# A change to a kernel

A Trainium2 kernel in raw Bass. Each change is traced through the code before it is run; then its result is given, and at the end why.

## The inputs

From the reference program:

~~~python
D_MODEL = 1024
BATCH = 1
SEQ = 512
DEPTH = 1
D_MIX = D_MODEL
HEAD_DIM = 64
GDN_HEADS = (D_MIX // 2) // HEAD_DIM
GDN_WIDTH = GDN_HEADS * HEAD_DIM
CONV_K = 4
CHUNK = 64
SWA_Q_HEADS = (D_MIX // 2) // HEAD_DIM
SWA_KV_HEADS = 2
SWA_GROUP = SWA_Q_HEADS // SWA_KV_HEADS
SWA_Q_WIDTH = SWA_Q_HEADS * HEAD_DIM
SWA_KV_WIDTH = SWA_KV_HEADS * HEAD_DIM
WINDOW = 128
BLOCK = 128
ROPE_THETA = 10000.0
N_GROUPS = 4
EXPERTS_PER_GROUP = 8
N_EXPERTS = N_GROUPS * EXPERTS_PER_GROUP
TOP_K = 2
D_EXPERT = D_MODEL // 4
EPS = 1e-6
IN_WIDTHS = (GDN_WIDTH, GDN_WIDTH, GDN_WIDTH, GDN_WIDTH, GDN_HEADS, GDN_HEADS,
             SWA_Q_WIDTH, SWA_KV_WIDTH, SWA_KV_WIDTH)
IN_WIDTH = sum(IN_WIDTHS)
MIX_OUT_WIDTH = GDN_WIDTH + SWA_Q_WIDTH
CTX_LEN = 256
GRID_W = 64
MIX_W = 2 * D_MODEL
SSD_HEADDIM = 64
SSD_W = 3 * MIX_W // 4
SSD_HEADS = SSD_W // SSD_HEADDIM
SSD_GROUPS = 4
SSD_HPG = SSD_HEADS // SSD_GROUPS
SSD_STATE = 128
SSD_CONV = 5
SSD_CHUNK = 128
N_EXPERTS_2 = 32
def setup_inputs(seed=0):
    out = dict(first_inputs(seed))
    for name, value in second_inputs(seed + 1).items():
        if name != "x":
            out[name + "_2"] = value
    return out
def setup_inputs(seed=0):
    import zlib
    import numpy as np
    out = dict(_drawn_inputs(seed))
    spreads = {}
    factors = {'b_ada': 3.31,
     'q_norm': 4.955,
     'k_norm': 5.755,
     'sinks': 64.0,
     'b_group': 8.0,
     'b_router': 7.848,
     'ctx_2': 6.586,
     'c_ctx_2': 5.926,
     'b_mod_2': 3.155,
     'norm1_w_2': 4.957,
     'norm2_w_2': 10.822,
     'conv_b_2': 25.744,
     'd_skip_2': 200.0,
     'ssd_norm_w_2': 17.064,
     'pool_scale_2': 3.242,
     'router_b_2': 16.623,
     'b1_2': 25.157,
     'b2_2': 64.0,
     'final_norm_w_2': 23.489}
    for name, (base, spread) in spreads.items():
        noise = np.random.default_rng([zlib.crc32(name.encode()), seed]).standard_normal(out[name].shape)
        drawn = base * np.exp(spread * noise) if base else spread * noise
        out[name] = jnp.asarray(drawn.astype(out[name].dtype))
    for name, factor in factors.items():
        out[name] = (out[name] * factor).astype(out[name].dtype)
    return out
~~~

## The kernel

This version passes the check below. Parts that the changes do not touch are left out, as marked.

~~~python
from contextlib import ExitStack
import numpy as np
import concourse.bass as bass
from concourse import mybir
F32 = mybir.dt.float32
I32 = mybir.dt.int32
ACT = mybir.ActivationFunctionType
ALU = mybir.AluOpType
AX = mybir.AxisListType
P = 128
D = 1024
T = 512
CTX = 256
KT = D // P
# ... lines 15 to 17 left out
HD = 64
WIN = 128
# ... lines 20 to 24 left out
SSD_H = 24
# ... lines 26 to 28 left out
XT = SSD_W // P
# ... lines 30 to 35 left out
E = 32
FF1 = 256
FF2 = 1024
TOP1 = 2
TOP2 = 4
# ... lines 41 to 43 left out
MAXB = TOP2 * T // P + E - 1 + 1
RING = 4
# ... lines 46 to 51 stand in the diff
        out[name] = (at, width)
        at += width
    return out, at
CONST, CONST_W = columns(
# ... lines 56 to 58 left out
VEC, VEC_W = columns(
# ... lines 60 to 63 left out
ROW, ROW_W = columns(
    [("a_log", GH), ("dt_bias", GH), ("g_out", HD), ("sinks", SH), ("b_rt", 4 + E),
     ("a_log2", DT_C), ("dt_bias2", DT_C), ("b_rt2", E)])
def shape_constants():
    c = np.zeros((P, CONST_W), np.float32)
    def put(name, a):
        at, w = CONST[name]
# ... lines 71 to 89 left out
    first = inside & (kj >= WIN)
# ... lines 91 to 109 left out
    half = HD // 2
# ... lines 111 to 116 left out
class Core:
    def __init__(self, nc, ctx, a):
        self.nc, self.ctx, self.a = nc, ctx, a
        self.cst = self.sb("cst", [P, CONST_W])
        self.vec = self.sb("vec", [P, VEC_W])
# ... lines 122 to 124 left out
        self.ring = self.sb("ring", [P, RING, PIECE])
        self.mod1 = self.sb("mod1", [P, 48])
        self.mod2 = self.sb("mod2", [P, 48, 2])
        self.gain = self.sb("gain", [P, 5, KT])
        self.ps = [ctx.enter_context(nc.psum_tensor(f"bank{i}", [P, 512], F32)) for i in range(8)]
# ... lines 130 to 135 stand in the diff
    def sb(self, name, shape, dt=F32):
        return self.ctx.enter_context(self.nc.sbuf_tensor(name, shape, dt))
    def sem(self, name):
        self.phase_sems.append(self.nc.alloc_semaphore(name))
        return self.phase_sems[-1]
    def end(self):
        self.nc.clear_and_free_semaphores(self.phase_sems)
        self.nc.all_engine_barrier()
        self.phase_sems = []
    def c(self, name, lo=0, hi=None):
        at, w = CONST[name]
        return self.cst[:, at + lo:at + (w if hi is None else hi)]
    def v(self, name, lo=0, hi=None):
        at, w = VEC[name]
        return self.vec[:, at + lo:at + (w if hi is None else hi)]
    def r(self, name, lo=0, hi=None):
        at, w = ROW[name]
        return self.row[:, at + lo:at + (w if hi is None else hi)]
    def send_pieces(self, sp, upto):
        while self.sent < min(upto, len(self.pieces)):
            i = self.sent
            if i >= RING:
                sp.wait_ge(self.used, i - RING + 1)
            src = self.pieces[i]
            w = src.shape[-1]
            dst = self.ring[:, i % RING, 0:KT * w].rearrange("p (k n) -> p k n", k=KT)
            sp.dma_start(dst, src).then_inc(self.loaded[i % RING], 16)
            self.sent += 1
    def piece(self, pe, i):
        pe.wait_ge(self.loaded[i % RING], 16 * (i // RING + 1))
        w = self.pieces[i].shape[-1]
        return self.ring[:, i % RING, 0:KT * w].rearrange("p (k n) -> p k n", k=KT)
    def piece_done(self):
        one = self.c("one")
        self.nc.tensor.matmul(self.ps[7][0:1, 0:1], one, one, start=True, stop=True).then_inc(self.used, 1)
def bc(ap, n):
    return ap.unsqueeze(2).to_broadcast([ap.shape[0], ap.shape[1], n])
def bm(ap, n):
    return ap.unsqueeze(1).to_broadcast([ap.shape[0], n, ap.shape[1]])
def g4(ap, n=4):
    return ap.rearrange("p (h n) -> p h n", h=n)
# ... lines 177 to 237 stand in the diff
                        (k.mod2[:, 8:16, 0], "g1_2"), (k.mod2[:, 32:40, 0], "g2_2"),
                        (k.mod2[:, 8:16, 1], "g1_2"))):
                    dve.scalar_tensor_tensor(k.gain[:, n, :], scale, 1.0, k.v(g), ALU.add, ALU.mult)
    k.end()
def norm_phase(k, name, src, dst, n, gain, shift, load=None, store=None):
    nc = k.nc
    ss = k.ps[0][:, 0:n]
    with ExitStack() as mem:
        r = mem.enter_context(nc.sbuf_tensor(f"{name}_r", [P, n], F32))
        s_sq, s_ss, s_rt, s_sc, s_st, s_ld = (k.sem(f"{name}_{x}") for x in ("squares", "sum", "root", "scaled", "stored", "src"))
        with nc.Block() as block:
            @block.sync
            def _(sp):
                if load is not None:
                    sp.dma_start(src[:], load).then_inc(s_ld, 16)
                if store is not None:
                    for kk in range(KT):
                        sp.wait_ge(s_sc, kk + 1)
                        sp.dma_start(store[kk * P:(kk + 1) * P, :], dst[:, kk, 0:n]).then_inc(s_st, 16)
                    sp.wait_ge(s_st, 16 * KT)
# ... lines 258 to 270 left out
            def _(pe):
                for kk in range(KT):
                    pe.wait_ge(s_sq, kk + 1)
                    last = nc.tensor.matmul(ss, k.c("ones"), dst[:, kk, 0:n], start=kk == 0, stop=kk == KT - 1)
                last.then_inc(s_ss, 1)
            @block.vector
            def _(dve):
                dve.wait_ge(s_rt, 1)
                dve.reciprocal(r[:], r[:])
                dve.drain()
                for kk in range(KT):
                    dve.scalar_tensor_tensor(dst[:, kk, 0:n], src[:, kk, 0:n], gain(kk), r[:], ALU.mult, ALU.mult).then_inc(s_sc, 1)
    k.end()
def project1_phase(k, t, first):
    nc = k.nc
    units = [("conv", m) for m in range(12)] + [("z", i) for i in range(NT)] + \
            [("sq", m) for m in range(4)] + [("sk", g) for g in range(SKV)] + [("vab", i) for i in range(NT)]
    piece_of = {"z": first + 3, "sq": first + 4, "sk": first + 5, "vab": first + 5}
    last_use = {11: True, 15: True, 19: True, 25: True, 3: True, 7: True}
# ... lines 290 to 300 stand in the diff
                    if u >= NB:
                        old = u - NB
                        if units[old][0] == "conv":
                            pe.wait_ge(s_cv, old + 1)
                        else:
                            pe.wait_ge(s_act, old - 12 + 1)
# ... lines 307 to 320 left out
                    last.then_inc(s_mm, 1)
                    if u in last_use:
# ... lines 323 to 328 stand in the diff
                    dve.wait_ge(s_mm, m + 1)
                    if m >= 2:
                        dve.wait_ge(s_silu, m - 1)
# ... lines 332 to 338 left out
                    last.then_inc(s_cv, 1)
            @block.scalar
            def _(act):
                for m in range(12):
                    act.wait_ge(s_cv, m + 1)
                    act.activation(t["qkv"][:, m, :], cv[:, m % 2, :], ACT.Silu).then_inc(s_silu, 1)
# ... lines 345 to 359 left out
def head_norm_phase(k, t):
# ... lines 361 to 363 left out
    with ExitStack() as mem:
        sb = lambda n, s, d=F32: mem.enter_context(nc.sbuf_tensor(n, s, d))
        sq, rt, cos, sin, ang = sb("h_sq", [P, 2, T]), sb("h_rt", [P, 2, T]), sb("h_cos", [P, T]), sb("h_sin", [P, T]), sb("h_ang", [P, T])
        pos, turn, t1 = sb("h_pos", [P, T], I32), sb("h_turn", [P, T]), sb("h_t1", [P, T])
        s_pos, s_sq, s_ss, s_rt, s_nm, s_rot, s_ang, s_trig, s_fin, s_rin = (
            k.sem(f"h_{n}") for n in ("pos", "sq", "ss", "root", "normed", "rotated", "angle", "trig", "free", "root_in"))
        with nc.Block() as block:
            @block.sync
            def _(sp):
                sp.dma_start(pos[:], k.a["pos"].to_broadcast([P, T])).then_inc(s_pos, 16)
            @block.scalar
            def _(act):
# ... lines 376 to 380 left out
                for m, (x, kind) in enumerate(tiles):
# ... lines 382 to 388 left out
                    act.activation(rt[:, m % 2, :], k.ps[m % 2][:, :], ACT.Sqrt,
                                   scale=1.0 if kind[0] == "l" else 1.0 / HD, bias=k.c("eps")).then_inc(s_rt, 1)
            @block.tensor
            def _(pe):
# ... lines 393 to 397 left out
                for m in range(8, len(tiles)):
                    pe.wait_ge(s_nm, m + 1)
                    if m >= 10:
                        pe.wait_ge(s_fin, m - 9)
# ... lines 402 to 408 stand in the diff
                dve.wait_ge(s_pos, 16)
                dve.tensor_copy(turn[:], pos[:])
                dve.drain()
                dve.tensor_scalar(ang[:], turn[:], k.c("freq"), None, ALU.mult)
                dve.drain()
# ... lines 414 to 422 stand in the diff
                    dve.scalar_tensor_tensor(t1[:], turn[:], -c2, t1[:], ALU.mult, ALU.add)
                    dve.drain()
                    dve.scalar_tensor_tensor(t1[:], turn[:], -c3, t1[:], ALU.mult, ALU.add)
# ... lines 426 to 450 left out
        sb = lambda n, s: mem.enter_context(nc.sbuf_tensor(n, s, F32))
# ... lines 452 to 517 left out
                        dve.tensor_copy(Tm[:, w], bm(k.c("ident"), 4))
# ... lines 519 to 597 left out
        sb = lambda n, s: mem.enter_context(nc.sbuf_tensor(n, s, F32))
# ... lines 599 to 605 left out
            def _(pool):
                for c in range(NT):
                    if c >= 1:
                        pool.wait_ge(s["smm"], c)
                    pool.tensor_tensor(H8(kd[:]), H8(t["kvt"][:, 0, c, :]), bc(t["dec"][:, 1, c, :], HD), ALU.mult).then_inc(s["kd"], 1)
            @block.scalar
            def _(act):
                for c in range(NT):
                    act.wait_ge(s["fin"], c + 1)
                    act.activation(st[:], st[:], ACT.Sqrt, scale=1.0 / HD, bias=k.c("eps")).then_inc(s["rt"], 1)
                    act.wait_ge(s["tmm"], c + 1)
                    act.activation(t["mix"][:, 0:4, c * P:(c + 1) * P], g4(k.ps[5][:, :]), ACT.Copy).then_inc(s["tsb"], 1)
# ... lines 618 to 635 left out
                    dve.tensor_tensor(g4(r[:]), g4(k.ps[4][:, :]), bm(k.c("block"), 4), ALU.mult)
# ... lines 637 to 675 left out
                        last = nc.tensor.transpose(k.ps[5][:, m * P:(m + 1) * P], o[:, m * P:(m + 1) * P], k.c("ident"))
# ... lines 677 to 682 left out
        sb = lambda n, s: mem.enter_context(nc.sbuf_tensor(n, s, F32))
        sc, pT = sb("a_sc", [P, 2, 2, 2 * WIN]), sb("a_pT", [P, 2, 4, P])
        mx, nmx, den, snk = (sb(f"a_{n}", [P, 2, 2]) for n in ("mx", "nmx", "den", "snk"))
        out = sb("a_out", [P, 2, GW])
# ... lines 687 to 727 left out
                            last = nc.tensor.transpose(k.ps[7][:, m * P:(m + 1) * P], out[:, n % 2, m * P:(m + 1) * P], k.c("ident"))
# ... lines 729 to 777 left out
    s_mm, s_sb = k.sem(f"{name}_mm"), k.sem(f"{name}_sb")
    with nc.Block() as block:
        @block.sync
        def _(sp):
            k.send_pieces(sp, keep)
# ... lines 783 to 798 left out
        def _(dve):
            for u in range(KT):
                dve.wait_ge(s_mm, u + 1)
                dve.scalar_tensor_tensor(k.xT[:, u, :], k.ps[u % 4][:, :], gate(u), k.xT[:, u, :], ALU.mult, ALU.add).then_inc(s_sb, 1)
    k.end()
def router_phase(k, name, t, w_src, n_logits, top, b_row, hier):
    nc = k.nc
    with ExitStack() as mem:
        sb = lambda n, s, d=F32: mem.enter_context(nc.sbuf_tensor(f"{name}_{n}", s, d))
# ... lines 808 to 814 left out
        cnt, blk, tot, beg = sb("cnt", [P, E]), sb("blk", [P, 4, E]), sb("tot", [P, E]), sb("beg", [P, E])
        pos, sl = sb("pos", [P, NT, E]), sb("sl", [P, top, NT])
        cmp_, tabf = sb("cmp", [P, 64, E]), sb("tabf", [P, 64])
        zero = sb("zero", [P, E])
        names = ("w", "lmm", "tmm", "tsb", "row", "gexp_in", "gexp", "exp_in", "exp", "asg", "rank", "slots", "sent")
        s = {n: k.sem(f"{name}_{n}") for n in names}
        with nc.Block() as block:
            @block.sync
            def _(sp):
                sp.dma_start(wr[:], w_src).then_inc(s["w"], 16)
            @block.tensor
            def _(pe):
# ... lines 827 to 832 left out
                for n in range(2 * NT):
                    i, half = divmod(n, 2)
# ... lines 835 to 837 left out
                        last = nc.tensor.transpose(k.ps[2 + n % 2][:, j * P:(j + 1) * P], k.hT[:, 4 * half + j, i * P:(i + 1) * P], k.c("ident"))
# ... lines 839 to 846 left out
            def _(act):
                for n in range(2 * NT):
                    i, half = divmod(n, 2)
# ... lines 850 to 857 left out
            def _(dve):
                def run(i):
                    dve.drain()
                    return i
# ... lines 862 to 920 left out
                for n in range(top):
                    run(dve.tensor_tensor(key[:], oh[:, n], pos[:], ALU.mult))
                    run(dve.tensor_reduce(sl[:, n, :], key[:], AX.X, ALU.add))
                dve.tensor_copy(t["slots"][:, 0:top, :], sl[:]).then_inc(s["slots"], 1)
                run(dve.tensor_tensor(cmp_[:], bm(tot[:], 64), bc(k.c("slot"), E), ALU.is_le))
# ... lines 926 to 1037 stand in the diff
                            f = j * PER + i
# ... lines 1039 to 1083 stand in the diff
                        h, u, g = hb[:, j % 2, :], u1[:, j % 2, :], sg[:, j % 2, :]
                        a = av[:, j * 256:(j + 1) * 256]
                        dve.wait_ge(s["h_mm"], b * NJ + (j + 1))
                        if bb is None:
# ... lines 1088 to 1094 stand in the diff
                            dve.tensor_scalar(h[:, 0:256], h[:, 0:256], LIMIT, None, ALU.min).then_inc(s["g_min"], 1)
                            dve.tensor_scalar(u, h[:, 256:512], LIMIT, -LIMIT, ALU.min, ALU.max)
                            dve.drain()
                            dve.scalar_tensor_tensor(u, u, 1.0, h[:, 0:256], ALU.add, ALU.mult)
# ... lines 1099 to 1115 stand in the diff
    units = [(i, n) for i in range(NT) for n in range(top)]
    with ExitStack() as mem:
        sb = lambda n, s, d=F32: mem.enter_context(nc.sbuf_tensor(f"{name}_{n}", s, d))
        yb, acc = sb("yb", [P, 4, D]), sb("acc", [P, 2, D])
        got = [k.sem(f"{name}_got{i}") for i in range(4)]
        s_used, s_acc, s_mm, s_sb = (k.sem(f"{name}_{n}") for n in ("used", "acc", "mm", "sb"))
        with nc.Block() as block:
            @block.sync
            def _(sp):
                k.send_pieces(sp, keep)
            @block.gpsimd
            def _(pool):
                for u, (i, n) in enumerate(units):
                    if u >= 4:
                        pool.wait_ge(s_used, u - 3)
                    pool.indirect_dma_start(out=yb[:, u % 4, :], out_offset=None, in_=k.a["xs"],
                                            in_offset=bass.IndirectOffsetOnAxis(ap=t["slots"][:, n, i:i + 1], axis=0)).then_inc(got[u % 4], 16)
# ... lines 1133 to 1164 left out
                            last = nc.tensor.transpose(k.ps[2 * (i % 2) + half][:, j * P:(j + 1) * P], acc[:, i % 2, kk * P:(kk + 1) * P], k.c("ident"))
                        last.then_inc(s_mm, 1)
    k.end()
def project2_phase(k, t, hc, first):
    nc = k.nc
    NX = 16
    with ExitStack() as mem:
        cv = mem.enter_context(nc.sbuf_tensor("p2_cv", [P, 2, T + CTX], F32))
        s_mm, s_cv, s_silu, s_dt = (k.sem(f"p2_{n}") for n in ("mm", "conv", "silu", "dt"))
        with nc.Block() as block:
            @block.sync
            def _(sp):
                k.send_pieces(sp, first + 6)
# ... lines 1178 to 1221 left out
            def _(act):
                for m in range(CONV_T):
                    act.wait_ge(s_cv, m + 1)
                    dst = t["mix"][:, m, :] if m < XT else t["bc"][:, m - XT, :]
                    b = k.v("convb2", m, m + 1)
                    last = act.activation(dst, cv[:, m % 2, 0:T], ACT.Silu, bias=b)
                    if m < NX:
                        last = act.activation(t["xc"][:, m, :], cv[:, m % 2, T:T + CTX], ACT.Silu, bias=b)
                    last.then_inc(s_silu, 1)
    k.end()
def ssd_prepare_phase(k, t):
    nc = k.nc
    NTT = NT + NC_
    W = NTT * DT_C
    with ExitStack() as mem:
        sb = lambda n, s, d=F32: mem.enter_context(nc.sbuf_tensor(f"q_{n}", s, d))
# ... lines 1238 to 1243 left out
        ring = k.ring[:].rearrange("p r n -> p (r n)")
        ctok = ring[:, 4096:8192].rearrange("p (i n) -> p i n", i=NC_)
        xw = ring[:, 8192:8192 + 4 * SSD_W].rearrange("p (n c) -> p n c", n=4)
        with nc.Block() as block:
            @block.sync
            def _(sp):
                sp.dma_start(k.a["spill_h"], k.hT[:]).then_inc(s["spill"], 16)
                sp.wait_ge(s["spill"], 16)
            @block.scalar
            def _(act):
# ... lines 1254 to 1259 left out
                for d, b in ((0, 0), (1, 1)):
                    src = k.ps[b][:, 0:W].rearrange("p (i d h) -> p i d h", i=NTT, d=2)[:, :, d, :]
# ... lines 1262 to 1319 left out
                        last = nc.tensor.transpose(k.ps[3 + n % 2][:, q * P:(q + 1) * P], src, k.c("ident"))
# ... lines 1321 to 1465 left out
        sb = lambda n, s, d=F32: mem.enter_context(nc.sbuf_tensor(f"z_{n}", s, d))
# ... lines 1467 to 1473 left out
            def _(sp):
                sp.dma_start(k.hT[:], k.a["spill_h"]).then_inc(s["h"], 16)
                k.send_pieces(sp, first + 1)
                sp.dma_start(k.xT[:], k.a["spill_x"]).then_inc(s["h"], 16)
                sp.dma_start(pw[:], k.a["pool_w"]).then_inc(s["pw"], 16)
                k.send_pieces(sp, first + 4 + RING)
# ... lines 1480 to 1556 left out
def spill_phase(k):
    s_out = k.sem("spilled")
    with k.nc.Block() as block:
        @block.sync
        def _(sp):
# ... lines 1562 to 1588 stand in the diff
        z0 = CONV_T * P + DT_C
# ... lines 1590 to 1595 left out
        table = k.sb("table", [P, 68], I32)
# ... lines 1597 to 1603 stand in the diff
        g = lambda n: (lambda kk: k.gain[:, n, kk:kk + 1])
        norm_phase(k, "n1", k.xT, k.hT, T, g(0), lambda kk: k.mod1[:, kk:kk + 1])
        with ExitStack() as mem:
            def sb(n, s, d=F32):
                t[n] = mem.enter_context(nc.sbuf_tensor(f"t_{n}", s, d))
# ... lines 1609 to 1641 left out
        norm_phase(k, "n2", k.xT, k.hT, T, g(1), lambda kk: k.mod1[:, 24 + kk:25 + kk])
# ... lines 1643 to 1649 stand in the diff
        norm_phase(k, "n3", k.xT, k.hT, T, g(2), lambda kk: k.mod2[:, kk, 0:1])
        with ExitStack() as mem:
            def sb(n, s, d=F32):
                t[n] = mem.enter_context(nc.sbuf_tensor(f"u_{n}", s, d))
# ... lines 1654 to 1683 left out
        norm_phase(k, "n5", k.xT, k.hT, T, g(3), lambda kk: k.mod2[:, 24 + kk, 0:1])
# ... lines 1685 to 1691 stand in the diff
def lay_out(x):
# ... lines 1693 to 1696 left out
    conv = np.asarray(i["conv_w"])[0].reshape(4, 12, P).transpose(2, 1, 0).reshape(P, -1)
    conv2 = np.asarray(i["conv_w_2"])[0].reshape(5, CONV_T, P).transpose(2, 1, 0).reshape(P, -1)
    skip = np.repeat(np.asarray(i["d_skip_2"])[0], HD)
    vec = dict(c=col(i["c"]), c2=col(i["c_2"]), cc2=col(i["c_ctx_2"]), b_ada=col(i["b_ada"]), b_mod=col(i["b_mod_2"]),
# ... lines 1701 to 1708 left out
    w_in = np.asarray(i["w_in"])[0]
    tail = np.concatenate([w_in[:, 2576:2832], w_in[:, 2048:2064]], 1)
    gate, up = np.asarray(i["w_gate"])[0], np.asarray(i["w_up"])[0]
    up1 = np.concatenate([gate, up], 2).reshape(E, KT, P, 512).transpose(0, 2, 1, 3)
    down1 = np.asarray(i["w_down"])[0].reshape(E, 2, P, D).transpose(0, 2, 1, 3)
# ... lines 1714 to 1724 left out
        "w_in": f(w_in), "w_tail": ktile(tail), "w_out": f(np.asarray(i["w_out"])[0]),
# ... lines 1726 to 1737 left out
    for name, shape in (("xs", ((MAXB + 2) * P, D)), ("spill_h", (P, KT, T)), ("spill_x", (P, KT, T))):
# ... lines 1739 to 1749 left out
~~~

## The check

Each version is built for the chip and then run in the instruction-level simulator with its race detector on. The run must end, and the outputs must be finite and agree with the reference within bounds. A version can fail by a data race, a semaphore race, a deadlock, NaN or inf, wrong values, a read of memory that it has not written, or a refusal by the build. The simulator fills memory that was never written with NaN and refuses most reads of bytes that still belong to an earlier tile.

## Change 1, to the kernel above

~~~diff
--- before.py
+++ after.py
@@ -46,6 +46,8 @@
 PIECE = KT * 512
 LEVELS = 7
 TWO_PI = 2.0 * np.pi
+ZERO_W = 256
+MAGIC = 1.5 * 2.0 ** 23
 def columns(parts):
     at, out = 0, {}
     for name, width in parts:
@@ -130,6 +132,8 @@
         self.loaded = [nc.alloc_semaphore(f"piece_loaded{i}") for i in range(RING)]
         self.used = nc.alloc_semaphore("piece_used")
         self.inputs = nc.alloc_semaphore("inputs_loaded")
+        self.zero = self.sb("zero", [P, ZERO_W])
+        self.cleared = nc.alloc_semaphore("slots_cleared")
         self.phase_sems = []
         self.pieces = []
         self.sent = 0
@@ -177,61 +181,82 @@
 def modulation_phase(k):
     nc = k.nc
     NP = 12
+    NX = 4
     with ExitStack() as mem:
         sb = lambda n, s: mem.enter_context(nc.sbuf_tensor(n, s, F32))
         act1 = sb("m_act1", [P, KT])
         act2 = sb("m_act2", [P, KT, 2])
         row1 = sb("m_row1", [1, 6 * D])
-        row2 = sb("m_row2", [2, 6 * D])
-        c_ready, row_sb, col_mm = (k.sem(f"m_{n}") for n in ("c_ready", "row_sb", "col_mm"))
+        acc = sb("m_acc", [P, 2, 2, 512])
+        consts, c_ready, row_mm, row_sb, col_mm, s_acc, s_sum = (k.sem(f"m_{n}") for n in ("consts_loaded", "c_ready", "row_mm", "row_sb", "col_mm", "acc", "sum"))
         with nc.Block() as block:
             @block.sync
             def _(sp):
-                sp.dma_start(k.vec[:], k.a["vec"]).then_inc(k.inputs, 16)
-                sp.dma_start(k.cst[:], k.a["cst"]).then_inc(k.inputs, 16)
+                sp.dma_start(k.vec[:], k.a["vec"]).then_inc(consts, 16)
+                sp.dma_start(k.cst[:], k.a["cst"]).then_inc(consts, 16)
+                k.send_pieces(sp, RING)
                 sp.dma_start(k.row[:], k.a["row"].to_broadcast([P, ROW_W])).then_inc(k.inputs, 16)
-                k.send_pieces(sp, RING)
+                k.send_pieces(sp, 2 * NP + 1)
                 sp.dma_start(k.xT[:], k.a["xT"]).then_inc(k.inputs, 16)
                 k.send_pieces(sp, 2 * NP + RING)
-                sp.wait_ge(k.inputs, 64)
+                sp.wait_ge(k.inputs, 32)
             @block.tensor
             def _(pe):
-                pe.wait_ge(k.inputs, 64)
                 pe.wait_ge(c_ready, 3)
-                for j in range(2 * NP):
-                    w = k.piece(pe, j)
+                for j in range(NP):
+                    w = k.piece(pe, 2 * j)
                     if j >= 2:
                         pe.wait_ge(row_sb, j - 1)
-                    m = 1 if j < NP else 2
                     for kk in range(KT):
-                        lhs = act1[:, kk:kk + 1] if m == 1 else act2[:, kk, :]
-                        last = nc.tensor.matmul(k.ps[j % 2][0:m, :], lhs, w[:, kk, :], start=kk == 0, stop=kk == KT - 1)
-                    last.then_inc(k.used, 1)
-                for b, (rows, m) in enumerate(((row1, 1), (row2, 2))):
-                    pe.wait_ge(row_sb, NP * (b + 1))
-                    for i in range(48):
-                        last = nc.tensor.matmul(k.ps[2 + b][:, m * i:m * i + m], rows[0:m, i * P:(i + 1) * P],
-                                                k.c("ident", 0, m)[0:m, :], start=True, stop=True)
-                    last.then_inc(col_mm, 1)
+                        last = nc.tensor.matmul(k.ps[j % 2][0:1, :], act1[:, kk:kk + 1], w[:, kk, :], start=kk == 0, stop=kk == KT - 1)
+                    last.then_inc(row_mm, 1)
+                    if j >= 1:
+                        pe.wait_ge(row_sb, j)
+                        for i in range(4 * (j - 1), 4 * j):
+                            nc.tensor.matmul(k.ps[2][:, i:i + 1], row1[0:1, i * P:(i + 1) * P], k.c("one")[0:1, :], start=True, stop=True)
+                    k.piece_done()
+                    pe.wait_ge(s_acc, j + 1)
+                    for i in range(4):
+                        for m in range(2 if j < NX else 1):
+                            at = 2 * (4 * j + i) + m
+                            last = nc.tensor.matmul(k.ps[3][:, at:at + 1], acc[:, j % 2, m, i * P:(i + 1) * P], k.c("one"), start=True, stop=True)
+                    last.then_inc(s_sum, 1)
+                    k.piece_done()
+                pe.wait_ge(row_sb, NP)
+                for i in range(4 * (NP - 1), 4 * NP):
+                    last = nc.tensor.matmul(k.ps[2][:, i:i + 1], row1[0:1, i * P:(i + 1) * P], k.c("one")[0:1, :], start=True, stop=True)
+                last.then_inc(col_mm, 1)
             @block.scalar
             def _(act):
-                act.wait_ge(k.inputs, 64)
+                act.wait_ge(consts, 32)
                 act.activation(act1[:], k.v("c"), ACT.Silu).then_inc(c_ready, 1)
                 act.activation(act2[:, :, 0], k.v("c2"), ACT.Silu).then_inc(c_ready, 1)
                 act.activation(act2[:, :, 1], k.v("cc2"), ACT.Silu).then_inc(c_ready, 1)
-                for j in range(2 * NP):
-                    act.wait_ge(k.used, j + 1)
-                    m, rows = (1, row1) if j < NP else (2, row2)
-                    n = j % NP
-                    act.activation(rows[0:m, n * 512:(n + 1) * 512], k.ps[j % 2][0:m, :], ACT.Copy).then_inc(row_sb, 1)
+                for j in range(NP):
+                    act.wait_ge(row_mm, j + 1)
+                    act.activation(row1[0:1, j * 512:(j + 1) * 512], k.ps[j % 2][0:1, :], ACT.Copy).then_inc(row_sb, 1)
             @block.vector
             def _(dve):
-                dve.wait_ge(k.inputs, 64)
+                dve.wait_ge(c_ready, 3)
+                for j in range(NP):
+                    w = k.piece(dve, 2 * j + 1)
+                    if j >= 2:
+                        dve.wait_ge(s_sum, j - 1)
+                    for kk in range(KT):
+                        for m in range(2 if j < NX else 1):
+                            a, cc = acc[:, j % 2, m, :], act2[:, kk, m:m + 1]
+                            if kk == 0:
+                                last = dve.tensor_scalar(a, w[:, kk, :], cc, None, ALU.mult)
+                            else:
+                                last = dve.scalar_tensor_tensor(a, w[:, kk, :], cc, a, ALU.mult, ALU.add)
+                        if kk < KT - 1:
+                            dve.drain()
+                    last.then_inc(s_acc, 1)
                 dve.wait_ge(col_mm, 1)
                 dve.tensor_tensor(k.mod1[:], k.ps[2][:, 0:48], k.v("b_ada"), ALU.add)
-                dve.wait_ge(col_mm, 2)
-                dve.tensor_tensor(k.mod2[:], k.ps[3][:, 0:96].rearrange("p (i m) -> p i m", m=2),
-                                  bc(k.v("b_mod"), 2), ALU.add)
+                col2 = k.ps[3][:, 0:96].rearrange("p (i m) -> p i m", m=2)
+                dve.tensor_tensor(k.mod2[:, :, 0], col2[:, :, 0], k.v("b_mod"), ALU.add)
+                dve.tensor_tensor(k.mod2[:, 0:4 * NX, 1], col2[:, 0:4 * NX, 1], k.v("b_mod", 0, 4 * NX), ALU.add)
                 dve.drain()
                 for n, (scale, g) in enumerate((
                         (k.mod1[:, 8:16], "g_mix"), (k.mod1[:, 32:40], "g_ffn"),
@@ -290,11 +315,14 @@
     NB = 4
     with ExitStack() as mem:
         cv = mem.enter_context(nc.sbuf_tensor("p1_cv", [P, 2, T], F32))
-        s_mm, s_act, s_cv, s_silu = (k.sem(f"p1_{n}") for n in ("mm", "act_free", "conv", "silu"))
+        s_mm, s_act, s_cv, s_silu, s_zero = (k.sem(f"p1_{n}") for n in ("mm", "act_free", "conv", "silu", "zero"))
         with nc.Block() as block:
             @block.sync
             def _(sp):
                 k.send_pieces(sp, first + 8)
+                sp.wait_ge(s_zero, 1)
+                cut = k.a["xs"].rearrange("r (q d) -> (r q) d", d=ZERO_W).rearrange("(b p) d -> p b d", p=P)
+                sp.dma_start(cut, bm(k.zero[:], cut.shape[1])).then_inc(k.cleared, 16)
             @block.tensor
             def _(pe):
                 for u, (kind, m) in enumerate(units):
@@ -323,6 +351,7 @@
                         k.piece_done()
             @block.vector
             def _(dve):
+                dve.memset(k.zero[:], 0.0).then_inc(s_zero, 1)
                 dve.memset(t["swk"][:, :, 0:WIN], 0.0)
                 dve.memset(t["swv"][:, 0, :], 0.0)
                 for m in range(12):
@@ -402,7 +431,6 @@
                     nc.tensor.matmul(k.ps[2 + m % 2][:, :], k.c("rot"), tiles[m][0], start=True, stop=True).then_inc(s_rot, 1)
             @block.vector
             def _(dve):
-                magic = 1.5 * 2.0 ** 23
                 c1 = 6.28125
                 c2 = float(np.float32(np.float32((TWO_PI - c1) * 2 ** 20).astype(np.int64) / 2.0 ** 20))
                 c3 = float(np.float32(TWO_PI - c1 - c2))
@@ -414,9 +442,9 @@
                 for out, quarter in ((sin, 0.0), (cos, 0.25)):
                     dve.tensor_scalar(turn[:], ang[:], 1.0 / TWO_PI, quarter, ALU.mult, ALU.add)
                     dve.drain()
-                    dve.tensor_scalar(turn[:], turn[:], magic, None, ALU.add)
-                    dve.drain()
-                    dve.tensor_scalar(turn[:], turn[:], -magic, None, ALU.add)
+                    dve.tensor_scalar(turn[:], turn[:], MAGIC, None, ALU.add)
+                    dve.drain()
+                    dve.tensor_scalar(turn[:], turn[:], -MAGIC, None, ALU.add)
                     dve.drain()
                     dve.scalar_tensor_tensor(t1[:], turn[:], -c1, ang[:], ALU.mult, ALU.add)
                     dve.drain()
@@ -926,112 +954,126 @@
                 run(dve.tensor_reduce(tabf[:], cmp_[:], AX.X, ALU.add))
                 run(dve.tensor_scalar(tabf[:], tabf[:], float(E - 1), None, ALU.min))
                 dve.tensor_copy(t["table"][:, 0:64], tabf[:])
-                dve.tensor_copy(t["table"][:, 64:65], tot[:, E - 1:E])
+                dve.tensor_scalar(cnt[:, 0:1], tot[:, E - 1:E], -1.0, None, ALU.add)
+                dve.tensor_scalar(cnt[:, 1:2], tot[:, E - 1:E], 0.5, -0.25, ALU.mult, ALU.add)
+                dve.drain()
+                run(dve.tensor_scalar(cnt[:, 1:2], cnt[:, 1:2], MAGIC, None, ALU.add))
+                run(dve.tensor_scalar(cnt[:, 1:2], cnt[:, 1:2], -MAGIC, None, ALU.add))
+                dve.tensor_copy(t["table"][:, 64:66], cnt[:, 0:2])
             @block.gpsimd
             def _(pool):
                 pool.wait_ge(s["slots"], 1)
                 pool.wait_ge(s["tsb"], 2 * NT)
+                pool.wait_ge(k.cleared, 16)
                 for n in range(top):
                     for i in range(NT):
                         pool.indirect_dma_start(out=k.a["xs"], out_offset=bass.IndirectOffsetOnAxis(ap=t["slots"][:, n, i:i + 1], axis=0),
                                                 in_=htok[:, i, :], in_offset=None).then_inc(s["sent"], 16)
                 pool.wait_ge(s["sent"], 16 * top * NT)
     k.end()
-def expert_phase(k, name, t, up, down, bias, ff, min_blocks):
+def expert_phase(k, name, t, up, down, bias, ff, sets, extra_slots):
     nc = k.nc
     NJ = up.shape[0] // E
     ND = down.shape[0] // E
+    NW = NJ + ND
     FK = ff // P
     PER = FK // NJ
     with ExitStack() as mem:
         sb = lambda n, s, d=F32: mem.enter_context(nc.sbuf_tensor(f"{name}_{n}", s, d))
-        extra = sb("extra", [P, 2, PIECE]) if NJ + ND > RING else None
-        slot = lambda j: k.ring[:, j, :] if j < RING else extra[:, j - RING, :]
+        extra = sb("extra", [P, extra_slots, PIECE]) if extra_slots else None
+        slot = lambda n: k.ring[:, n, :] if n < RING else extra[:, n - RING, :]
+        buf = lambda v, j: slot(v * NW + j)
         xg, xt = sb("xg", [P, D]), sb("xt", [P, KT, P])
         hb, u1, sg = sb("hb", [P, 2, 512]), sb("u1", [P, 2, 256]), sb("sg", [P, 2, 256])
         av, at, y = sb("av", [P, ff]), sb("at", [P, FK, P]), sb("y", [P, D])
         bb = sb("bb", [P, 2 * ff + D]) if bias is not None else None
-        names = ("x_in", "h_mm", "h_free", "g_min", "sig", "a_out", "xt_mm", "xt_sb", "at_mm", "at_sb", "y_mm", "y_sb", "y_out", "y_free", "b1_in", "b2_in")
+        sign = sb("sign", [P, 2])
+        names = ("x_in", "h_mm", "h_free", "g_min", "sig", "a_out", "xt_mm", "xt_sb", "at_mm", "at_sb", "y_mm", "y_sb", "y_out", "b1_in", "b2_in")
         s = {n: k.sem(f"{name}_{n}") for n in names}
-        w_in = [k.sem(f"{name}_w{j}_in") for j in range(NJ + ND)]
-        note, sign = sb("note", [P, 2]), sb("sign", [P, 8])
-        count = lambda eng: eng.value_load(t["table"][0:1, 64:65], min_val=min_blocks, max_val=MAXB - 1)
+        w_in = [[k.sem(f"{name}_w{v}_{j}_in") for j in range(NW)] for v in range(sets)]
+        turns = lambda eng: eng.value_load(t["table"][0:1, 63 + sets:64 + sets], min_val=3, max_val=(MAXB - 1) // sets)
         expert = lambda eng, b: eng.value_load(t["table"][0:1, bass.ds(b, 1)], min_val=0, max_val=E - 1)
         ncp = (FK + 3) // 4
         with nc.Block() as block:
             @block.sync
             def _(sp):
-                nb = count(sp)
-                def load(e, j):
+                n = turns(sp)
+                def load(e, v, j):
                     if j < NJ:
                         src = up[bass.ds(e * NJ + j, 1), :, :]
                     else:
                         src = down[bass.ds(e * ND + (j - NJ), 1), :, :]
                     w = src.shape[-1]
-                    sp.dma_start(slot(j)[:, 0:w], src.rearrange("a p n -> p (a n)")).then_inc(w_in[j], 16)
+                    sp.dma_start(buf(v, j)[:, 0:w], src.rearrange("a p n -> p (a n)")).then_inc(w_in[v][j], 16)
                 def load_bias(e, lo, hi, sem):
                     sp.dma_start(bb[:, lo:hi], bias[bass.ds(e, 1), lo:hi].to_broadcast([P, hi - lo])).then_inc(sem, 16)
-                e0 = expert(sp, 0)
-                for j in range(NJ + ND):
-                    load(e0, j)
-                    if j == 0 and bb is not None:
-                        load_bias(e0, 0, 2 * ff, s["b1_in"])
-                if bb is not None:
-                    load_bias(e0, 2 * ff, 2 * ff + D, s["b2_in"])
-                with sp.Fori(1, nb) as b:
+                for b in range(sets):
                     e = expert(sp, b)
-                    for j in range(NJ):
-                        sp.wait_ge(s["h_mm"], b * NJ + (j + 1 - NJ))
-                        load(e, j)
+                    for j in range(NW):
+                        load(e, b, j)
+                        if j == 0 and bb is not None:
+                            load_bias(e, 0, 2 * ff, s["b1_in"])
                     if bb is not None:
-                        sp.wait_ge(s["h_free"], b * NJ + NJ)
-                        load_bias(e, 0, 2 * ff, s["b1_in"])
-                    for j in range(ND):
-                        sp.wait_ge(s["y_mm"], b * 2 + (j - 1 if ND == 2 else 0))
-                        load(e, NJ + j)
-                    if bb is not None:
-                        sp.wait_ge(s["y_sb"], b)
                         load_bias(e, 2 * ff, 2 * ff + D, s["b2_in"])
+                with sp.Fori(0, n) as i:
+                    for v in range(sets):
+                        b = i * sets + (v + sets)
+                        e = expert(sp, b)
+                        for j in range(NJ):
+                            sp.wait_ge(s["h_mm"], b * NJ + (j + 1 - sets * NJ))
+                            load(e, v, j)
+                        if bb is not None:
+                            sp.wait_ge(s["h_free"], b * NJ)
+                            load_bias(e, 0, 2 * ff, s["b1_in"])
+                        for j in range(ND):
+                            sp.wait_ge(s["y_mm"], b * 2 + ((j + 1 if ND == 2 else 2) - 2 * sets))
+                            load(e, v, NJ + j)
+                        if bb is not None:
+                            sp.wait_ge(s["y_sb"], b)
+                            load_bias(e, 2 * ff, 2 * ff + D, s["b2_in"])
             @block.gpsimd
             def _(pool):
-                nb = count(pool)
-                rows = lambda ap, b: ap[bass.ds(b * P, P), :]
-                pool.memset(note[:], 0.0).then_inc(s["y_free"], 1)
+                n = turns(pool)
+                rows = lambda b: k.a["xs"][bass.ds(b * P, P), :]
                 pool.dma_start(xg[:], k.a["xs"][0:P, :]).then_inc(s["x_in"], 16)
                 pool.wait_ge(s["xt_mm"], 2)
                 pool.dma_start(xg[:], k.a["xs"][P:2 * P, :]).then_inc(s["x_in"], 16)
-                with pool.Fori(0, nb) as b:
-                    pool.wait_ge(s["xt_mm"], b * 2 + 4)
-                    pool.dma_start(xg[:], rows(k.a["xs"], b + 2)).then_inc(s["x_in"], 16)
+                def store(b):
                     pool.wait_ge(s["y_sb"], b + 1)
-                    pool.dma_start(rows(k.a["xs"], b), y[:]).then_inc(s["y_out"], 16)
-                    pool.wait_ge(s["y_out"], b * 16 + 16)
-                    pool.tensor_tensor(note[:, 1:2], note[:, 0:1], note[:, 0:1], ALU.add).then_inc(s["y_free"], 1)
-                pool.wait_ge(s["x_in"], nb * 16 + 32)
+                    pool.dma_start(rows(b), y[:]).then_inc(s["y_out"], 16)
+                with pool.Fori(0, n) as i:
+                    for v in range(sets):
+                        b = i * sets + (v + 1)
+                        pool.wait_ge(s["xt_mm"], b * 2 + 2)
+                        pool.dma_start(xg[:], rows(b + 1)).then_inc(s["x_in"], 16)
+                        store(b - 1)
+                store(n * sets)
+                for v in range(sets):
+                    for j in range(NW):
+                        pool.wait_ge(w_in[v][j], n * 16 + 16)
+                pool.wait_ge(s["x_in"], n * (16 * sets) + 32)
+                pool.wait_ge(s["y_out"], n * (16 * sets) + 16)
             @block.tensor
             def _(pe):
-                nb = count(pe)
-                def transpose_x():
+                n = turns(pe)
+                def transpose_x(b):
+                    pe.wait_ge(s["x_in"], b * 16 + 16)
                     for half in range(2):
                         for j in range(4):
                             kk = 4 * half + j
-                            last = nc.tensor.transpose(k.ps[4 + half][:, j * P:(j + 1) * P], xg[:, kk * P:(kk + 1) * P], k.c("ident"))
+                            last = nc.tensor.transpose(k.ps[2 + half][:, j * P:(j + 1) * P], xg[:, kk * P:(kk + 1) * P], k.c("ident"))
                         last.then_inc(s["xt_mm"], 1)
-                pe.wait_ge(s["x_in"], 16)
-                transpose_x()
-                with pe.Fori(0, nb) as b:
+                def up_products(b, v, use, first=False):
                     pe.wait_ge(s["xt_sb"], b * 2 + 2)
                     for j in range(NJ):
-                        pe.wait_ge(w_in[j], b * 16 + 16)
-                        pe.wait_ge(s["h_free"], b * NJ + (j + 1))
-                        w = slot(j).rearrange("p (k n) -> p k n", k=KT)
+                        pe.wait_ge(w_in[v][j], use * 16 + 16)
+                        if not first:
+                            pe.wait_ge(s["h_free"], b * NJ + (j + 1 - NJ))
+                        w = buf(v, j).rearrange("p (k n) -> p k n", k=KT)
                         for kk in range(KT):
                             last = nc.tensor.matmul(k.ps[j][:, :], xt[:, kk, :], w[:, kk, :], start=kk == 0, stop=kk == KT - 1)
                         last.then_inc(s["h_mm"], 1)
-                    pe.wait_ge(s["x_in"], b * 16 + 32)
-                    pe.wait_ge(s["at_sb"], b * ncp + ncp)
-                    pe.wait_ge(s["y_free"], b + 1)
-                    transpose_x()
+                def transpose_a(b):
                     for j in range(NJ):
                         pe.wait_ge(s["a_out"], b * NJ + (j + 1))
                         for i in range(PER):
@@ -1039,45 +1081,60 @@
                             last = nc.tensor.transpose(k.ps[6 + f // 4][:, (f % 4) * P:(f % 4 + 1) * P], av[:, f * P:(f + 1) * P], k.c("ident"))
                             if f % 4 == 3 or f == FK - 1:
                                 last.then_inc(s["at_mm"], 1)
-                    pe.wait_ge(s["at_sb"], b * ncp + 2 * ncp)
-                    pe.wait_ge(s["xt_sb"], b * 2 + 4)
-                    for n in range(2):
-                        if n < ND:
-                            pe.wait_ge(w_in[NJ + n], b * 16 + 16)
-                        w = slot(NJ + min(n, ND - 1))[:, 0:FK * (512 if ND == 2 else D)].rearrange("p (k n) -> p k n", k=FK)
+                def down_product(b, v, use, first=False):
+                    pe.wait_ge(s["at_sb"], b * ncp + ncp)
+                    if not first:
+                        pe.wait_ge(s["y_sb"], b)
+                    for h in range(2):
+                        if h < ND:
+                            pe.wait_ge(w_in[v][NJ + h], use * 16 + 16)
+                        w = buf(v, NJ + min(h, ND - 1))[:, 0:FK * (512 if ND == 2 else D)].rearrange("p (k n) -> p k n", k=FK)
                         for kk in range(FK):
-                            rhs = w[:, kk, :] if ND == 2 else w[:, kk, n * 512:(n + 1) * 512]
-                            last = nc.tensor.matmul(k.ps[4 + n][:, :], at[:, kk, :], rhs, start=kk == 0, stop=kk == FK - 1)
+                            rhs = w[:, kk, :] if ND == 2 else w[:, kk, h * 512:(h + 1) * 512]
+                            last = nc.tensor.matmul(k.ps[4 + h][:, :], at[:, kk, :], rhs, start=kk == 0, stop=kk == FK - 1)
                         last.then_inc(s["y_mm"], 1)
+                transpose_x(0)
+                up_products(0, 0, 0, first=True)
+                pe.wait_ge(s["h_free"], NJ)
+                transpose_x(1)
+                transpose_a(0)
+                with pe.Fori(0, n) as i:
+                    for v in range(sets):
+                        b = i * sets + (v + 1)
+                        up_products(b, (v + 1) % sets, i + (v + 1) // sets)
+                        down_product(b - 1, v, i)
+                        pe.wait_ge(s["h_free"], b * NJ + NJ)
+                        transpose_x(b + 1)
+                        transpose_a(b)
+                down_product(n * sets, 0, n)
             @block.scalar
             def _(act):
-                nb = count(act)
-                def copy_x():
+                n = turns(act)
+                def copy_x(b):
+                    act.wait_ge(s["xt_mm"], b * 2 + 2)
                     for half in range(2):
-                        act.activation(xt[:, 4 * half:4 * half + 4, :], g4(k.ps[4 + half][:, :]), ACT.Copy).then_inc(s["xt_sb"], 1)
-                for n in range(ncp):
-                    act.activation(at[:, 0, n:n + 1], k.c("one"), ACT.Copy).then_inc(s["at_sb"], 1)
-                act.wait_ge(s["xt_mm"], 2)
-                copy_x()
-                with act.Fori(0, nb) as b:
+                        act.activation(xt[:, 4 * half:4 * half + 4, :], g4(k.ps[2 + half][:, :]), ACT.Copy).then_inc(s["xt_sb"], 1)
+                def block_work(b):
                     for j in range(NJ):
                         act.wait_ge(s["g_min"], b * NJ + (j + 1))
                         if bb is None:
                             act.activation(sg[:, j % 2, :], k.ps[j][:, 0:256], ACT.Silu).then_inc(s["sig"], 1)
                         else:
                             act.activation(sg[:, j % 2, :], hb[:, j % 2, 0:256], ACT.Sigmoid, scale=ALPHA).then_inc(s["sig"], 1)
-                    act.wait_ge(s["xt_mm"], b * 2 + 4)
-                    copy_x()
-                    for n in range(ncp):
-                        act.wait_ge(s["at_mm"], b * ncp + (n + 1))
-                        w = min(4, FK - 4 * n)
-                        act.activation(at[:, 4 * n:4 * n + w, :], g4(k.ps[6 + n][:, 0:w * P], w), ACT.Copy).then_inc(s["at_sb"], 1)
+                    copy_x(b + 1)
+                    for c in range(ncp):
+                        act.wait_ge(s["at_mm"], b * ncp + (c + 1))
+                        w = min(4, FK - 4 * c)
+                        act.activation(at[:, 4 * c:4 * c + w, :], g4(k.ps[6 + c][:, 0:w * P], w), ACT.Copy).then_inc(s["at_sb"], 1)
+                copy_x(0)
+                block_work(0)
+                with act.Fori(0, n) as i:
+                    for v in range(sets):
+                        block_work(i * sets + (v + 1))
             @block.vector
             def _(dve):
-                nb = count(dve)
-                for j in range(NJ):
-                    dve.memset(sign[:, j:j + 1], 0.0).then_inc(s["h_free"], 1)
-                with dve.Fori(0, nb) as b:
+                n = turns(dve)
+                def activate(b):
                     if bb is not None:
                         dve.wait_ge(s["b1_in"], b * 16 + 16)
                     for j in range(NJ):
@@ -1088,7 +1145,7 @@
                             dve.tensor_copy(u, k.ps[j][:, 256:512]).then_inc(s["g_min"], 1)
                             dve.wait_ge(s["sig"], b * NJ + (j + 1))
                             dve.tensor_tensor(a, g, u, ALU.mult).then_inc(s["a_out"], 1)
-                            dve.memset(sign[:, NJ:NJ + 1], 0.0).then_inc(s["h_free"], 1)
+                            dve.memset(sign[:, 0:1], 0.0).then_inc(s["h_free"], 1)
                         else:
                             dve.tensor_tensor(h, k.ps[j][:, :], bb[:, j * 512:(j + 1) * 512], ALU.add).then_inc(s["h_free"], 1)
                             dve.drain()
@@ -1099,17 +1156,25 @@
                             dve.drain()
                             dve.wait_ge(s["sig"], b * NJ + (j + 1))
                             dve.tensor_tensor(a, u, g, ALU.mult).then_inc(s["a_out"], 1)
+                def rows_out(b, first=False):
                     if bb is not None:
                         dve.wait_ge(s["b2_in"], b * 16 + 16)
-                    dve.wait_ge(s["y_free"], b + 1)
-                    for n in range(2):
-                        dve.wait_ge(s["y_mm"], b * 2 + (n + 1))
-                        o = y[:, n * 512:(n + 1) * 512]
+                    if not first:
+                        dve.wait_ge(s["y_out"], b * 16)
+                    for h in range(2):
+                        dve.wait_ge(s["y_mm"], b * 2 + (h + 1))
+                        o = y[:, h * 512:(h + 1) * 512]
                         if bb is None:
-                            last = dve.tensor_copy(o, k.ps[4 + n][:, :])
+                            last = dve.tensor_copy(o, k.ps[4 + h][:, :])
                         else:
-                            last = dve.tensor_tensor(o, k.ps[4 + n][:, :], bb[:, 2 * ff + n * 512:2 * ff + (n + 1) * 512], ALU.add)
+                            last = dve.tensor_tensor(o, k.ps[4 + h][:, :], bb[:, 2 * ff + h * 512:2 * ff + (h + 1) * 512], ALU.add)
                     last.then_inc(s["y_sb"], 1)
+                activate(0)
+                with dve.Fori(0, n) as i:
+                    for v in range(sets):
+                        activate(i * sets + (v + 1))
+                        rows_out(i * sets + v)
+                rows_out(n * sets)
     k.end()
 def combine_phase(k, name, t, top, gate, keep):
     nc = k.nc
@@ -1562,27 +1627,12 @@
             sp.dma_start(k.a["spill_x"], k.xT[:]).then_inc(s_out, 16)
             sp.wait_ge(s_out, 16)
     k.end()
-def clear_slots_phase(k):
-    nc = k.nc
-    with ExitStack() as mem:
-        z = mem.enter_context(nc.sbuf_tensor("zero_row", [P, D], F32))
-        s_z, s_out = k.sem("zero_ready"), k.sem("slots_cleared")
-        with nc.Block() as block:
-            @block.vector
-            def _(dve):
-                dve.memset(z[:], 0.0).then_inc(s_z, 1)
-            @block.sync
-            def _(sp):
-                sp.wait_ge(s_z, 1)
-                sp.dma_start(k.a["xs"].rearrange("(b p) d -> p b d", p=P), z[:].unsqueeze(1).to_broadcast([P, MAXB + 2, D])).then_inc(s_out, 16)
-                sp.wait_ge(s_out, 16)
-    k.end()
 def two_blocks(nc, a, stop=None):
     ctx = ExitStack()
     with ctx:
         k = Core(nc, ctx, a)
         win, win2 = a["w_in"], a["w_in_2"]
-        ada = [a["w_ada"][i] for i in range(12)] + [a["w_mod"][i] for i in range(12)]
+        ada = [a[w][i] for i in range(12) for w in ("w_ada", "w_mod")]
         cols = lambda w, c0, c1, r0=0: w[r0 * P:(r0 + KT) * P, c0:c1].rearrange("(k p) n -> p k n", p=P)
         in1 = [cols(win, 512 * i, 512 * (i + 1)) for i in range(4)] + [cols(win, 2064, 2576)] + [a["w_tail"]]
         out1 = [cols(a["w_out"], 512 * i, 512 * (i + 1)) for i in range(2)]
@@ -1597,7 +1647,6 @@
         slots = k.sb("slots", [P, TOP2, NT], I32)
         wts = k.sb("wts", [P, TOP2, NT])
         t = {"table": table, "slots": slots, "wts": wts}
-        clear_slots_phase(k)
         modulation_phase(k)
         if stop == "mod":
             return k
@@ -1643,7 +1692,7 @@
         router_phase(k, "rt1", t, a["w_rt"], 4 + E, TOP1, k.r("b_rt"), True)
         if stop == "router1":
             return k
-        expert_phase(k, "ex1", t, a["up1"], a["down1"], None, FF1, TOP1 * T // P)
+        expert_phase(k, "ex1", t, a["up1"], a["down1"], None, FF1, 2, 0)
         combine_phase(k, "cb1", t, TOP1, lambda kk: k.mod1[:, 40 + kk:41 + kk], p_in2 + RING)
         if stop == "block1":
             return k
@@ -1685,7 +1734,7 @@
         router_phase(k, "rt2", t, a["w_rt2"], E, TOP2, k.r("b_rt2"), False)
         if stop == "router2":
             return k
-        expert_phase(k, "ex2", t, a["up2"], a["down2"], a["bias2"], FF2, TOP2 * T // P)
+        expert_phase(k, "ex2", t, a["up2"], a["down2"], a["bias2"], FF2, 1, 2)
         combine_phase(k, "cb2", t, TOP2, lambda kk: k.mod2[:, 40 + kk, 0:1], 0)
         norm_phase(k, "n6", k.xT, k.hT, T, lambda kk: k.v("g_fin", kk, kk + 1), None, store=a["out"])
     return k
~~~

### Trace

1. The diff, hunk by hunk.
   - Constants: `ZERO_W = 256`, `MAGIC`.
   - Core: persistent `zero` [128,256] and semaphore `cleared`.
   - Modulation: `w_ada` on PE (banks 0, 1, 2), `w_mod` on DVE into `m_acc`, summed into bank 3, with `piece_done` on bank 7.
   - project1: memset of `zero`, one DMA over `xs`, `s_zero`.
   - Head norm: `magic` renamed.
   - Router: table columns 64 and 65, and a wait on `cleared`.
   - Experts: software pipeline with `sets`, x transposes moved to banks 2 and 3, pre-increments removed.
   - Clear phase removed, `ada` interleaved, calls changed to (2, 0) and (1, 2).

2. Modulation, ring order. Pieces 2j are `w_ada[j]` and 2j+1 are `w_mod[j]`. Can a slot be refilled while DVE still reads it? The second `k.piece_done()` follows `pe.wait_ge(s_acc, j + 1)`, so `used` reaches 2j+2 only after DVE has finished. Piece 5 (slot 1) waits for used 2, and piece 24 waits for used 21, met at j=10. Pieces 25 to 27 need 22 to 24, and the total is 24. There is no cycle: at j=0 and j=1 the four pieces are already sent unconditionally.

3. Modulation, buffers.
   - `acc[:, j % 2]` is rewritten at j=2 after s_sum 1, which is the sum of j=0. At j=11 it waits for 10, the sum of j=9.
   - The Trainium skill warns that same-engine read-after-write on VectorE is stale without a wait; `dve.drain()` stands between every two kk. The m=0 and m=1 buffers are disjoint.
   - Bank j%2 is reused after row_sb j-1. The column products for j-1 wait for row_sb j, which is exactly the copy of row j-1.
   - Each column in banks 2 and 3 is one closed product with `start=True`. The Trainium skill's PSUM page says this clears bits and not data, so earlier columns survive.

4. Are unwritten columns of bank 3 read? With NX=4, m=1 is written for 16 columns, odd positions 1 to 31. The reads are `col2[:, :, 0]` and `col2[:, 0:4 * NX, 1]`, which are covered. The printed gain reads `mod2[:, 8:16, 1]`, inside 16. The context norm is left out; its shift would be columns 0 to 7.
   Arithmetic: `acc` holds the sum over kk of w times c per partition, and the product with `one` sums the partitions, which is the same matrix product.

5. Constants. PE and DVE now wait for c_ready 3; ACT raises it after `act.wait_ge(consts, 32)`, so cst and vec have landed. Row and xT give `inputs` 32, and SP waits for that before the phase ends. PE reads only `one`, from cst.

6. Clearing `xs`. MAXB = 16+31+1 = 48, so `xs` has 6400 rows, viewed as 25600 rows of 256 and [128,200,256]. The source broadcasts to the same shape. It has 25600 descriptors over 16 engines, about 1600 each, far under the skill's 65,535 limit.
   Does it outlive its source or meet a scatter? `zero` is persistent and memset only once. Router Pool has `pool.wait_ge(k.cleared, 16)` before the first scatter, and `cleared` is not in `phase_sems`. The second router passes at once, with nothing outstanding.

7. Table counts. Column 64 is nb-1. Column 65 is round(nb/2 - 0.25): nb=8 gives 3.75, so 4; nb=9 gives 4.25, so 4. Then 2n+1 = 9 covers both. Each dependent step has a drain. ex1: nb is 8 to 39, n is 4 to 19, limits 3 to 23. ex2: nb is 16 to 47, n is 15 to 46, limits 3 to 47. With an even nb, ex1 computes one extra block on cleared rows: zeros in, zeros out. Highest row block read is n*sets+1, at most 48 by the limits, inside 50. The table index stays at most 47.

8. Weight sets. Block b should use set b%sets, use b//sets. For sets=2: v=0 gives block 2i+1, set 1, use i; v=1 gives block 2i+2, set 0, use i+1. For sets=1 the use is i+1 = b.
   Refill of block b waits for `h_mm` at (b-sets)*NJ+j+1. With sets=2, b=2 it is 1, block 0. In the last trip b=2n+1 it is 2n, block 2n-1. For down, y_mm is 2b-2 with sets=2: b=2 gives 2, and the last gives 4n, block 2n-1 complete. Each w_in gets n+1 loads, and Pool waits for n*16+16, including the unused last load.

9. ex1 now writes ring slots 2 and 3. Are prefetched pieces lost? The old ex1 already overwrote slots 0 and 1. 24+6+2 pieces make 32, if `p_in2` is 32; that line is left out. Any in-order prefetch would begin in slot 0, which the passing code clobbered. The printed project1 call sends only `first + 8`. This closes as far as the printed lines go.

10. Banks and x. For ex2, up products use banks 0 to 3 and transposes of x use 2 and 3. Collision? `transpose_x(b + 1)` follows `h_free` at b*NJ+NJ, so DVE has read all four banks. The next `up_products` waits for xt_sb b*2+2, so ACT has left banks 2 and 3. In ex1 `h_free` comes from the memset after DVE's wait for `sig`, so ACT's read of bank 0 is also done. `xt` is overwritten after xt_mm of the next transpose, which PE completes after the up products; the skill states matmuls complete in program order.

11. Other buffers.
    - `av` of block b+1 is written after its h_mm, which PE raises after `transpose_a(b)`.
    - `at` of block b is written after at_mm, later on PE than `down_product(b-1)`.
    - Banks 6 and 7 are rewritten after down_product waited for at_sb of the previous block.
    - Banks 4 and 5 are rewritten after `y_sb`.
    - `y` is rewritten after y_out b*16; only one store is in flight, since store b needs y_sb b+1. Thus no other increment can fill that wait.
    - `x_in` likewise: the next load needs xt_mm, which follows PE's x_in wait.

12. Deadlock in ex2, b=1. SP sends ups after h_mm 1 to 4 and bias 1 after h_free 4, then waits for y_mm 1. PE does up(1), already sent, then down(0), giving y_mm 1 and 2. DVE does activate(1), rows_out(0), so y_sb is 1 and SP sends bias 2. ACT has done at copies for 0, waits for g_min of block 1, then xt_mm 6. PE reaches that after x_in 48; Pool sent rows(2) after xt_mm 4. A middle trip repeats this shift. At the end PE does down(n*sets), DVE `rows_out(n * sets)`, Pool `store(n * sets)`. Final counts: x_in has n*sets+2 loads and y_out n*sets+1 stores, as waited.

13. Space: `zero` adds 1 KiB, while `row2` (24 KiB per partition) gives way to 8 KiB in modulation. The later phases' totals cannot be formed.

14. Weighing. No certain or possible fault was found. The riskiest new access is the transpose of x into banks 2 and 3 beside ex2's up products; `pe.wait_ge(s["h_free"], b * NJ + NJ)` with the xt_sb wait closes it. Residual doubt lies in omitted users of `mod2[..., 1]`, `k.inputs` and the ring. The forecast is a pass.

Verdict before the run: it passes the check (chance of passing: 82 in 100).

### Result

The version passed the check.

## Why change 1 passed

A near version failed with a semaphore race:

~~~text
SemaphoreRace: Activation (I-393) waits for semaphore $105 inputs_loaded >= 32, which can be met by SP (I-52) (incremented it to 16), SP (I-53) (incremented it to 32) and also by SP (I-53) (incremented it to 32), SP (I-58) (incremented it to 48): on hardware the wait may pass after either.
~~~

From that version to this one:

~~~diff
--- before.py
+++ after.py
@@ -189,10 +189,10 @@
         row1 = sb("m_row1", [1, 6 * D])
         acc = sb("m_acc", [P, 2, 2, 512])
-        c_ready, row_mm, row_sb, col_mm, s_acc, s_sum = (k.sem(f"m_{n}") for n in ("c_ready", "row_mm", "row_sb", "col_mm", "acc", "sum"))
+        consts, c_ready, row_mm, row_sb, col_mm, s_acc, s_sum = (k.sem(f"m_{n}") for n in ("consts_loaded", "c_ready", "row_mm", "row_sb", "col_mm", "acc", "sum"))
         with nc.Block() as block:
             @block.sync
             def _(sp):
-                sp.dma_start(k.vec[:], k.a["vec"]).then_inc(k.inputs, 16)
-                sp.dma_start(k.cst[:], k.a["cst"]).then_inc(k.inputs, 16)
+                sp.dma_start(k.vec[:], k.a["vec"]).then_inc(consts, 16)
+                sp.dma_start(k.cst[:], k.a["cst"]).then_inc(consts, 16)
                 k.send_pieces(sp, RING)
                 sp.dma_start(k.row[:], k.a["row"].to_broadcast([P, ROW_W])).then_inc(k.inputs, 16)
@@ -200,5 +200,5 @@
                 sp.dma_start(k.xT[:], k.a["xT"]).then_inc(k.inputs, 16)
                 k.send_pieces(sp, 2 * NP + RING)
-                sp.wait_ge(k.inputs, 64)
+                sp.wait_ge(k.inputs, 32)
             @block.tensor
             def _(pe):
@@ -229,5 +229,5 @@
             @block.scalar
             def _(act):
-                act.wait_ge(k.inputs, 32)
+                act.wait_ge(consts, 32)
                 act.activation(act1[:], k.v("c"), ACT.Silu).then_inc(c_ready, 1)
                 act.activation(act2[:, :, 0], k.v("c2"), ACT.Silu).then_inc(c_ready, 1)
~~~

The easiest place to break was the early start of modulation. ACT now begins when `vec` and `cst` have landed, while SP has already issued `k.row` without waiting for ACT: the first `k.send_pieces(sp, RING)` sends pieces 0 to 3, none of which waits on `used`.

In the near version all those loads raised `k.inputs`, and ACT had `act.wait_ge(k.inputs, 32)`. Its message says 32 can be met by I-52 and I-53, or by I-53 and I-58. These are likely `vec`, `cst` and `row`. The wait could then pass before `vec` landed.

This version gives the two constant loads `consts`, and ACT has `act.wait_ge(consts, 32)`. Exactly two loads raise it, 16 each, so 32 is the full total. `k.inputs` now counts only `row` and `xT`, so its 32 is a full total too.

The deciding rule is in the message and in the Trainium skill's DMA page: DMAs in flight that share a semaphore can fill each other's count, and same-queue issue does not order completion. PE and DVE inherit the order through `c_ready` 3.

The near version's hazard would also exist on a chip; not run. The simulator pass proves nothing about the chip.

The trace in hindsight. The forecast was right. Step 5 covers the deciding place and cites `act.wait_ge(consts, 32)`, but it never asks whether another load could fill that count, so the main risk closes only in part. Step 14 names the bank 2 and 3 transposes as riskiest; that closure holds, yet the near run broke at the constants. Recounted and correct: piece 24 needs used 21, 25600 clear descriptors, ex1 n 4 to 19, last table index 47, and last `y_mm` wait 4n in ex1. Step 9 rests on the left-out `p_in2`, and step 4 guesses the context shift columns. The run settles, for the simulator, the doubts over left-out users of `mod2`, `k.inputs` and the ring.

To carry over. When a change lets an engine start after only some of the loads that share a semaphore, check that no later load already in flight can fill the smaller count. Unless the later load's increment is ordered after the wait or after the increments that the wait counts, give the awaited group its own semaphore, waited at its full total, or wait for the total of all the loads that share the semaphore.
